# A change to a kernel

A Trainium2 kernel in raw Bass. Each change is traced through the code before it is run; then its result is given, and at the end why.

## The inputs

From the reference program:

~~~python
D_MODEL = 1024
BATCH = 1
SEQ = 1024
DEPTH = 1
N_MEM = 256
RET_HEADS = 4
RET_DV = D_MODEL // 2 // RET_HEADS
RET_DK = RET_DV // 2
RET_QK_W = RET_HEADS * RET_DK
RET_V_W = RET_HEADS * RET_DV
DIFF_HEADS = 4
DIFF_DH = D_MODEL // 2 // DIFF_HEADS // 2
DIFF_DV = 2 * DIFF_DH
DIFF_QK_W = DIFF_HEADS * 2 * DIFF_DH
DIFF_V_W = DIFF_HEADS * DIFF_DV
MIX_W = RET_V_W + DIFF_V_W
IN_COLS = 2 * RET_QK_W + 2 * RET_V_W + 2 * DIFF_QK_W + DIFF_V_W
XATTN_HEADS = 4
XATTN_DH = D_MODEL // XATTN_HEADS
D_FF = ((8 * D_MODEL // 3 + 127) // 128) * 128
RET_CHUNK = 128
Q_BLOCK = 128
ROPE_BASE = 10000.0
EPS = 1e-6
CHUNK = 64
N_MIXERS = 2
N_POOL_LAYERS = (DEPTH + N_MIXERS - 1) // N_MIXERS
N_GLA_LAYERS = DEPTH // N_MIXERS
POOL_WIDTH = D_MODEL
POOL_WINDOWS = (2, 4, 8, 16)
POOL_GROUPS = len(POOL_WINDOWS)
POOL_GROUP_DIM = POOL_WIDTH // POOL_GROUPS
GLA_HEADS = 4
GLA_KEY_WIDTH = D_MODEL // 2
GLA_VALUE_WIDTH = D_MODEL
GLA_HEAD_K = GLA_KEY_WIDTH // GLA_HEADS
def setup_inputs(seed=0):
    out = dict(first_inputs(seed))
    for name, value in second_inputs(seed + 1).items():
        if name != "x":
            out[name + "_2"] = value
    return out
def setup_inputs(seed=0):
    import zlib
    import numpy as np
    out = dict(_drawn_inputs(seed))
    spreads = {}
    factors = {'ffn1_norm': 4.518,
     'ret_out_norm': 7.858,
     'diff_lq1': 7.277,
     'diff_lk1': 8.0,
     'diff_out_norm': 5.625,
     'xattn_norm': 8.0,
     'mem_norm': 8.0,
     'ffn2_norm': 7.998,
     'norm_w_2': 4.281,
     'pool_group_b_2': 5.313,
     'final_norm_w_2': 7.99,
     'diff_lq2': 8.0,
     'diff_lk2': 8.0}
    for name, (base, spread) in spreads.items():
        noise = np.random.default_rng([zlib.crc32(name.encode()), seed]).standard_normal(out[name].shape)
        drawn = base * np.exp(spread * noise) if base else spread * noise
        out[name] = __import__('jax').numpy.asarray(drawn.astype(out[name].dtype))
    for name, factor in factors.items():
        out[name] = (out[name] * factor).astype(out[name].dtype)
    return out
~~~

## The kernel

This version passes the check below. Parts that the changes do not touch are left out, as marked.

~~~python
from contextlib import ExitStack
import numpy as np
import concourse.bass as bass
from concourse import mybir
ALU = mybir.AluOpType
ACT = mybir.ActivationFunctionType
AX = mybir.AxisListType
F32 = mybir.dt.float32
F32R = mybir.dt.float32r
P = 128
S = 1024
D = 1024
KT = D // P
TT = S // P
# ... lines 15 to 17 left out
M = 256
MT = M // P
H = 4
EPS = 1e-6
LAMBDA_INIT = 0.2
DIFF_SCALE = 0.125
XATTN_SCALE = 0.0625
# ... lines 25 to 27 left out
C_ID, C_MASK, C_ONES, C_DECAY, C_ZETA, C_XI, C_XI2, C_GCH, C_INV, C_COLS = (
# ... lines 29 to 52 left out
def plan():
    at, n, u = {}, 0, 0
# ... lines 55 to 68 left out
        at[name] = (n, u)
# ... lines 70 to 73 left out
def build(nc, a, consts, rot, spill, out):
    at = plan()
    N = {k: v[0] for k, v in at.items()}
    U = {k: v[1] for k, v in at.items()}
    UNITS = U["end"]
    R_XT, R_FFN1, R_WOUT, R_WO, R_FFN2 = 0, 8, 16, 24, 32
    with ExitStack() as ctx:
        sem = lambda name: ctx.enter_context(nc.semaphore(name))
# ... lines 82 to 86 left out
        def over(name, shape, dt, offset):
            return nc.alloc_sbuf_tensor_at(name, shape, dt, offset=offset)
        K1 = 1024
        a_xt = base[0]
        xt = here("xt", [P, KT, S])
        a_r0 = base[0]
# ... lines 93 to 97 left out
        PAD = 16
        t1, t2, t3 = (here(f"t{i}", [P, PAD + S]) for i in (1, 2, 3))
        T1, T2, T3 = (t[:, PAD:PAD + S] for t in (t1, t2, t3))
        a_acc = base[0]
        acc, rstd, acc2, rfin = here("acc", [P, S]), here("rstd", [P, S]), here("acc2", [P, S]), here("rfin", [P, S])
        cst = here("cst", [P, C_COLS])
# ... lines 104 to 109 left out
        ident, ones = cst[:, C_ID:C_ID + P], cst[:, C_ONES:C_ONES + P]
        xin = over("xin", [P, TT, D], F32, a_r1)
        grow = over("grow", [P, P], F32, a_r1 + 32 * K1)
        lrow = over("lrow", [P, 4, 64], F32, a_r1 + 33 * K1)
        pa = over("pa", [P, 16, S], F32, a_r1)
        pb = over("pb", [P, 8, S], F32, a_xt)
        pa_f, pb_f = pa[:].rearrange("p t n -> p (t n)"), pb[:].rearrange("p t n -> p (t n)")
# ... lines 117 to 137 stand in the diff
        turned, raw_out = acc2, rfin
        e = ((T1, T2), (acc[:], rstd[:]))
        memh, meml, kxh, kxl = (over(nm, [P, KT, M], F32R, a_r0 + 8 * K1 * i) for i, nm in enumerate(("memh", "meml", "kxh", "kxl")))
        vxh, vxl = (over(nm, [P, MT, D], F32R, w0 + 8 * K1 * i) for i, nm in enumerate(("vxh", "vxl")))
        vf = over("vf", [P, KT, M], F32, a_acc + 8 * K1)
        memr = over("memr", [P, MT, D], F32, a_acc + 8 * K1)
        qsh, qsl = (over(nm, [P, 2, KT, P], F32R, w0 + 16 * K1 + 8 * K1 * i) for i, nm in enumerate(("qsh", "qsl")))
        pxh, pxl = (over(nm, [P, 2, KT, P], F32R, a_r0 + 8 * K1 * i) for i, nm in enumerate(("pxh", "pxl")))
        ex = (T1, T2)
        outrow = (T1, T2)
        fgain, frow = acc, acc2
        ps = ctx.enter_context(nc.psum_tensor("ps", [P, 4, S], F32))
        bank = lambda b: ps[:, b // 2, (b % 2) * 512:(b % 2) * 512 + 512]
        s_cst, s_vec, s_lrow, s_x, s_rot, s_mem, s_frow = map(sem, ("s_cst", "s_vec", "s_lrow", "s_x", "s_rot", "s_mem", "s_frow"))
        s_raw = [sem("s_raw0"), sem("s_raw1")]
        s_whi, s_wlo = sem("s_whi"), sem("s_wlo")
        s_mm, s_evac = sem("s_mm"), sem("s_evac")
        s_stat, s_ms = sem("s_stat"), sem("s_ms")
        s_setup_act, s_setup_dve, s_lam = sem("s_setup_act"), sem("s_setup_dve"), sem("s_lam")
        s_sqrt, s_rstd, s_sq2, s_acc2 = map(sem, ("s_sqrt", "s_rstd", "s_sq2", "s_acc2"))
        s_ahi, s_alo, s_sq, s_acc = sem("s_ahi"), sem("s_alo"), sem("s_sq"), sem("s_acc")
        s_silu, s_h, s_hhi, s_hlo = sem("s_silu"), sem("s_h"), sem("s_hhi"), sem("s_hlo")
        s_spill, s_reload = sem("s_spill"), sem("s_reload")
        s_dve, s_pool = sem("s_dve"), sem("s_pool")
        s_out = [sem("s_out0"), sem("s_out1")]
        (s_sg, s_rotd, s_qkh, s_qkl, s_vtr, s_ktr, s_vh, s_vl, s_kz, s_kzh, s_kzl, s_inner, s_inf, s_inh,
         s_inl, s_kv, s_r, s_rh, s_rl, s_o, s_rsq, s_rms, s_rroot, s_on, s_ytr, s_y) = map(sem, (
             "s_sg", "s_rotd", "s_qkh", "s_qkl", "s_vtr", "s_ktr", "s_vh", "s_vl", "s_kz", "s_kzh", "s_kzl",
             "s_inner", "s_inf", "s_inh", "s_inl", "s_kv", "s_r", "s_rh", "s_rl", "s_o", "s_rsq", "s_rms",
             "s_rroot", "s_on", "s_ytr", "s_y"))
        (s_dqh, s_dql, s_vt, s_dvtr, s_dvh, s_dvl, s_s, s_nm, s_exp, s_a, s_t, s_pth, s_ptl, s_pv, s_dsq,
# ... lines 169 to 174 stand in the diff
        (s_msq, s_mms, s_mroot, s_mn, s_mhi, s_mlo, s_khi, s_klo, s_vf, s_vxh, s_vxl, s_qh, s_ql, s_xs, s_xnm,
         s_xe, s_xn, s_xt, s_xph, s_xpl, s_xpv, s_xy, s_xyl, s_qc) = map(sem, (
             "s_msq", "s_mms", "s_mroot", "s_mn", "s_mhi", "s_mlo", "s_khi", "s_klo", "s_vf", "s_vxh", "s_vxl",
             "s_qh", "s_ql", "s_xs", "s_xnm", "s_xe", "s_xn", "s_xt", "s_xph", "s_xpl", "s_xpv", "s_xy", "s_xyl", "s_qc"))
        s_pd, s_phi, s_plo, s_psilu, s_pq, s_yy, s_fsq, s_fms, s_froot, s_fo = map(sem, (
            "s_pd", "s_phi", "s_plo", "s_psilu", "s_pq", "s_yy", "s_fsq", "s_fms", "s_froot", "s_fo"))
        def weights(name):
            return a[name].rearrange("l (k p) n -> p (l k) n", p=P)
        def landed(u):
            rotary = max(0, min(2, (u - U["win"]) // 2 + 1))
            return 16 * (u // 2 + 1 + (H - 1) * rotary)
        block = ctx.enter_context(nc.Block())
        @block.sync
        def _(sp):
            sp.dma_start(cst[:], consts).then_inc(s_cst, 16)
            xv = a["x"].rearrange("b (t p) d -> p (b t) d", p=P)
            for t in range(0, TT, 2):
                sp.dma_start(xin[:, t:t + 2], xv[:, t:t + 2]).then_inc(s_x, 16)
            def load(u, j, src, kn=KT, first=False):
                if not first:
                    sp.wait_ge(s_wlo, u - 1)
                sp.dma_start(raw[:, j, 0:kn], src).then_inc(s_raw[j], 16)
            def ffn(f, first):
                wg, wu = weights(f + "_w_gate"), weights(f + "_w_up")
                wd = weights(f + "_w_down")
                for c, (t0, k) in enumerate(CHUNKS):
# ... lines 201 to 210 left out
                    with sp.Fori(0, 2) as i:
                        for j in range(4):
                            load(u + 4 * i + j, j % 2, wd[:, t0:t0 + k, bass.ds(i * (4 * P) + j * P, P)], k)
            def project(u, w, count, col0=0):
                with sp.Fori(0, count // 4) as i:
                    for j in range(4):
                        load(u + 4 * i + j, j % 2, w[:, :, bass.ds(i * (4 * P) + (col0 + j * P), P)])
            ffn("ffn1", True)
            win = weights("w_in")
            for j in range(4):
                sp.wait_ge(s_wlo, U["win"] + j - 1)
                for h in range(H):
                    col = (j // 2) * 256 + 64 * h + 32 * (j % 2)
# ... lines 224 to 236 stand in the diff
            sp.dma_start(memr[:], a["mem"].rearrange("b (t p) d -> p (b t) d", p=P)).then_inc(s_mem, 16)
            project_units("wout", weights("w_out"), range(2, KT))
            project(U["wq"], weights("xattn_wq"), KT)
            project(U["wkv"], weights("xattn_wkv"), 2 * KT)
            project(U["wo"], weights("xattn_wo"), KT)
            ffn("ffn2", False)
            win2 = weights("pool_in_w_2")
            project(U["pool_u"], win2, KT)
            wg2 = a["pool_group_w_2"].rearrange("l g (k p) n -> p (l g) k n", p=P)
            for g in range(4):
                u = U["pool_g"] + 4 * g
# ... lines 248 to 251 left out
                if g == 0:
                    sp.wait_ge(s_stat, 6)
                    sp.dma_start(frow[0:1, :], a["final_norm_w_2"].rearrange("(o d) -> o d", o=1)).then_inc(s_frow, 16)
            project(U["pool_out"], weights("pool_out_w_2"), KT)
            for t in range(TT):
                sp.wait_ge(s_evac, N["final"] + t + 1)
                sp.dma_start(out[0, t * P:(t + 1) * P, :], outrow[t % 2]).then_inc(s_out[t % 2], 16)
            for j in range(2):
                sp.wait_ge(s_out[j], 16 * TT // 2)
        @block.tensor
        def _(pe):
# ... lines 263 to 266 left out
            def product(out_ap, pairs, first=True, last=True):
                for i, (lhs, rhs) in enumerate(pairs):
                    mm = pe.matmul(out_ap, lhs, rhs, start=first and i == 0, stop=last and i == len(pairs) - 1,
                                   skip_group_check=True)
                return mm
            def unit(n, u, j, slot, rh, rl, kts=range(KT), cols=S, ready=None):
# ... lines 273 to 284 left out
                mm.then_inc(s_mm, 1)
# ... lines 286 to 310 left out
            def ffn(f, rh, rl, hh, hl, r, pairs0):
                pairs = pairs0
# ... lines 313 to 321 left out
            pe.transpose(ps[:, 0, 0:G_ROWS], grow[0:G_ROWS, :], cst[0:G_ROWS, C_ID:C_ID + G_ROWS])
            pe.wait_ge(s_lam, 1)
            pe.matmul(ps[:, 0, 512:514], cst[0:1, C_ONES:C_ONES + P], small[0:1, 4:6], start=True, stop=True).then_inc(s_mm, 1)
            for m in range(KT):
                n = N["xt"] + m
                slot_free(n)
                for t in range(TT):
                    if m == 0 and t == 0:
                        pe.wait_ge(s_x, 16 * TT // 2)
                    mm = pe.transpose(ps[:, n % 4, t * P:(t + 1) * P], xin[:, t, m * P:(m + 1) * P], ident)
                mm.then_inc(s_mm, 1)
# ... lines 333 to 339 stand in the diff
                for h in range(H):
                    mm = pe.transpose(bank(4)[:, h * P:(h + 1) * P], vc[:, h], ident)
                mm.then_inc(s_vtr, 1)
# ... lines 343 to 384 stand in the diff
                if not first:
                    pe.wait_ge(s_y, i)
# ... lines 387 to 401 stand in the diff
            def scores(i, t, c):
                g = 8 * i + t
                w = (t + 1) * P
                rows = slice(64 * c, 64 * c + 64)
                pe.wait_ge(s_exp, 2 * g + c + 1)
                for c0 in range(0, w, 512):
                    c1 = min(c0 + 512, w)
                    product(ps[:, c, c0:c1], [(qq[rows, t * P:w], kk[rows, c0:c1])
                                              for qq, kk in ((dqh, dkh), (dqh, dkl), (dql, dkh))], last=False)
# ... lines 411 to 432 left out
            def turn_output(i, half, last=False):
                if half == 0:
                    pe.wait_ge(s_don, i + 1)
                pe.wait_ge(s_oadd, 8 * i + (12 if not last else 10) + half * (not last))
# ... lines 437 to 563 left out
        def _(act):
# ... lines 565 to 569 left out
            def loop_step(n0, u0, i, j):
                act.wait_ge(s_mm, 4 * i + (n0 + j + 1))
                act.wait_ge(s_raw[j % 2], 32 * i + landed(u0 + j + 2))
                act.activation(w_hi[:, j % 2], raw[:, j % 2], ACT.Copy).then_inc(s_whi, 1)
# ... lines 574 to 584 left out
            def root():
                roots[0] += 1
                act.wait_ge(s_ms, roots[0])
                act.activation(T2, T1, ACT.Sqrt).then_inc(s_sqrt, 1)
            def ffn(f, hh, pairs0, residual):
                pairs = pairs0
                hh_f = hh[:].rearrange("p t n -> p (t n)")
                for c, (t0, k) in enumerate(CHUNKS):
                    n0, u0 = N[f"{f}_up{c}"], U[f"{f}_up{c}"]
                    def up(i, opens=False):
                        for q in range(2):
# ... lines 596 to 599 left out
                            act.activation(T2, T1, ACT.Silu).then_inc(s_silu, 1)
                            loop_step(n0, u0, i, 2 * q + 1)
                            act.wait_ge(s_h, 2 * i + (pairs + q + 1))
                            act.wait_ge(s_rstd, 1)
                            act.activation(hh_f[:, bass.ds(i * (2 * S) + q * S, S)], T1, ACT.Copy).then_inc(s_hhi, 1)
# ... lines 605 to 624 left out
            act.dma_start(grow[G_RET:G_RET + H, :], a["ret_out_norm"].rearrange("l h p -> (l h) p")).then_inc(s_vec, 16)
            act.dma_start(grow[G_DIFF:G_DIFF + H, :], a["diff_out_norm"].rearrange("l h p -> (l h) p")).then_inc(s_vec, 16)
# ... lines 627 to 630 left out
            act.activation(mask_r[:], cst[:, C_MASK:C_MASK + P], ACT.Copy).then_inc(s_setup_act, 1)
            act.wait_ge(s_dve, 2)
            act.activation(small[0:1, 2:4], small[0:1, 0:2], ACT.Exp).then_inc(s_setup_act, 1)
            for u in range(2):
                act.wait_ge(s_raw[u], 16)
                act.activation(w_hi[:, u], raw[:, u], ACT.Copy).then_inc(s_whi, 1)
            act.wait_ge(s_evac, 1)
            for m in range(KT):
                n = N["xt"] + m
                act.wait_ge(s_mm, n + 1)
                act.activation(r0h[:, m], ps[:, n % 4], ACT.Copy, scale=gain[:, G_FFN1 + m:G_FFN1 + m + 1]).then_inc(s_ahi, 1)
                if m >= 2:
                    act.wait_ge(s_acc, m - 1)
                act.activation((T2, T3)[m % 2], ps[:, n % 4], ACT.Square).then_inc(s_sq, 1)
                act.activation(xt[:, m], ps[:, n % 4], ACT.Copy).then_inc(s_evac, 1)
            ffn("ffn1", r1h, 0, lambda n, m: split_residual(n, R_FFN1, m, r0h, gain[:, G_MIX:G_MIX + KT]))
            for j in range(4):
# ... lines 648 to 692 stand in the diff
                w = (t + 1) * P
                act.wait_ge(s_nm, 2 * (8 * i + t) + c + 1)
                act.wait_ge(s_t, 8 * i + t + 1)
                col = 2 * (t % 2) + c
                act.activation(e[t % 2][c][:, 0:w], ps[:, c, 0:w], ACT.Exp, bias=small[:, 16 + col:17 + col],
                               scale=DIFF_SCALE, accum_out=small[:, 20 + col:21 + col]).then_inc(s_exp, 1)
            def square_output(i):
                act.wait_ge(s_oadd, 8 * i + TT + 2)
                act.activation(turned[:], raw_out[:], ACT.Square).then_inc(s_dsq, 1)
# ... lines 702 to 704 left out
            def split_weights(g, t, reused):
# ... lines 706 to 708 left out
                act.activation(pth[:, t % 4, 0:t + 1].rearrange("p t n -> p (t n)"), ps[:, 2, 0:(t + 1) * P], ACT.Copy).then_inc(s_pth, 1)
            def head(i, first):
# ... lines 711 to 716 left out
                act.activation(dqh[:], q, ACT.Copy).then_inc(s_dqh, 1)
                act.activation(dkh[:], k, ACT.Copy).then_inc(s_dqh, 1)
# ... lines 719 to 726 left out
                act.activation(dv[:, :, 0], ps[:, 2].rearrange("p (t n) -> p t n", t=TT), ACT.Copy).then_inc(s_dvh, 1)
# ... lines 728 to 742 left out
            def split_output(count, src, xh, g=None):
                for k in range(KT):
                    scale = g[:, k:k + 1] if g is not None else 1.0
                    act.activation(xh[:, k], src[:, k], ACT.Copy, scale=scale).then_inc(s_yhi, 1)
            act.wait_ge(s_dy, 2 * H)
            split_output(0, y, r1h, ygain)
            act.wait_ge(s_mem, 16)
            for t in range(MT):
                act.activation((T3, T2)[t], memr[:, t], ACT.Square, accum_out=small[:, t:t + 1]).then_inc(s_msq, 1)
# ... lines 752 to 780 left out
            def xexp(i, par, first):
# ... lines 782 to 784 left out
                for h in range(H):
                    ins = act.activation(ex[par][:, h * M:(h + 1) * M], ps[:, 3 * par, h * M:(h + 1) * M], ACT.Exp, scale=XATTN_SCALE,
# ... lines 787 to 846 left out
        def _(dve):
# ... lines 848 to 858 left out
            def loop_step(n0, u0, i, j):
                dve.wait_ge(s_whi, 4 * i + (u0 + j + 3))
                dve.tensor_tensor(w_lo[:, j % 2], raw[:, j % 2], w_hi[:, j % 2].bitcast(F32), ALU.subtract).then_inc(s_wlo, 1)
                dve.wait_ge(s_wlo, 4 * i + (u0 + j + 3))
                dve.wait_ge(s_mm, 4 * i + (n0 + j + 1))
# ... lines 864 to 888 left out
            def ffn(f, hh, hl, pairs0, split):
                pairs = pairs0
                hh_f, hl_f = (t[:].rearrange("p t n -> p (t n)") for t in (hh, hl))
                xt_f = xt[:].rearrange("p t n -> p (t n)")
                for c, (t0, k) in enumerate(CHUNKS):
# ... lines 894 to 914 left out
                    if c < len(CHUNKS) - 1:
                        with dve.Fori(0, 2) as i:
                            for j in range(4):
# ... lines 918 to 920 left out
                                dve.scalar_tensor_tensor(out=xt_f[:, at_m], in0=ps[:, (n0 + j) % 4], scalar=0.5, in1=xt_f[:, at_m],
                                                         op0=ALU.mult, op1=ALU.add).then_inc(s_evac, 1)
# ... lines 923 to 936 left out
            for c in (4, 5):
                ins = dve.tensor_scalar(small[0:1, c:c + 1], small[0:1, 6:7], -LAMBDA_INIT, None, ALU.add)
                if c == 4:
                    link(ins)
            ins.then_inc(s_lam, 1)
            dve.wait_ge(s_mm, 1)
# ... lines 943 to 947 left out
            for u in range(2):
                dve.wait_ge(s_whi, u + 1)
                dve.tensor_tensor(w_lo[:, u], raw[:, u], w_hi[:, u].bitcast(F32), ALU.subtract).then_inc(s_wlo, 1)
            for m in range(KT):
                dve.wait_ge(s_evac, N["xt"] + m + 1)
                dve.scalar_tensor_tensor(out=r0l[:, m], in0=xt[:, m], scalar=gain[:, G_FFN1 + m:G_FFN1 + m + 1],
                                         in1=r0h[:, m].bitcast(F32), op0=ALU.mult, op1=ALU.subtract).then_inc(s_alo, 1)
                if m == 0:
                    dve.tensor_copy(acc[:], T2).then_inc(s_acc, 1)
                else:
                    dve.wait_ge(s_acc, m)
                    dve.tensor_tensor(acc[:], acc[:], (T2, T3)[m % 2], ALU.add).then_inc(s_acc, 1)
            ffn("ffn1", r1h, r1l, 0, lambda m: split_residual(R_FFN1, m, r0h, r0l, gain[:, G_MIX:G_MIX + KT]))
            for j in range(4):
                step(N["win"] + j, U["win"] + j, j % 2)
                if j == 0:
                    factors(N["win"], rstd)
                dve.tensor_tensor(pa[:, j], ps[:, (N["win"] + j) % 4], rstd[:], ALU.mult).then_inc(s_evac, 1)
            for dst, begin, count, first in ((pa_f, 1, 16, 0), (pb_f, 0, 8, 16)):
                if first == 16:
                    dve.wait_ge(s_spill, 16)
                with dve.Fori(begin, count // 4) as i:
                    for j in range(4):
                        loop_step(N["win"] + first, U["win"] + first, i, j)
                        dve.tensor_tensor(dst[:, bass.ds(i * (4 * S) + j * S, S)], ps[:, (N["win"] + first + j) % 4], rstd[:],
# ... lines 973 to 1008 stand in the diff
                dve.wait_ge(s_ra, 4 * i + 1)
# ... lines 1010 to 1042 stand in the diff
                col = 2 * (t % 2) + c
                dve.wait_ge(s_s, k + 1)
                dve.tensor_reduce(small[:, 52 + c:53 + c], ps[:, c, 0:(t + 1) * P], AX.X, ALU.max).then_inc(s_mx, 1)
                dve.wait_ge(s_mx, k + 1)
                dve.tensor_scalar(small[:, 16 + col:17 + col], small[:, 52 + c:53 + c], -DIFF_SCALE, None, ALU.mult).then_inc(s_nm, 1)
            def combine(i, t):
# ... lines 1049 to 1058 left out
                dve.scalar_tensor_tensor(out=e1, in0=e1, scalar=small[:, 50:51], in1=e0, op0=ALU.mult, op1=ALU.add).then_inc(s_a, 1)
# ... lines 1060 to 1062 left out
            def split_weights(g, t):
                dve.wait_ge(s_pth, g + 1)
                dve.tensor_tensor(ptl[:, t % 4, 0:t + 1].rearrange("p t n -> p (t n)"), ps[:, 2, 0:(t + 1) * P],
                                  pth[:, t % 4, 0:t + 1].rearrange("p t n -> p (t n)").bitcast(F32), ALU.subtract).then_inc(s_ptl, 1)
            def add_output(g, t):
# ... lines 1068 to 1072 left out
                dve.tensor_tensor(raw_out[:, at_t], raw_out[:, at_t], o[:, 0:P], ALU.add).then_inc(s_oadd, 1)
            def mean_square(i):
                dve.wait_ge(s_dsq, i + 1)
                dve.tensor_reduce(small[:, 40:48], turned[:].rearrange("p (t n) -> p t n", t=TT), AX.X, ALU.add).then_inc(s_dn, 1)
# ... lines 1077 to 1080 left out
                dve.tensor_scalar(small[:, 24:32], small[:, 40:48], EPS, None, ALU.add).then_inc(s_dms, 1)
            def normalize_output(i):
# ... lines 1083 to 1087 left out
                dve.tensor_tensor(turned[:].rearrange("p (t n) -> p t n", t=TT), raw_out[:].rearrange("p (t n) -> p t n", t=TT),
                                  small[:, 40:48].unsqueeze(2).to_broadcast([P, TT, P]), ALU.mult).then_inc(s_don, 1)
                dve.wait_ge(s_don, i + 1)
            def keep_output(i, half, at):
                dve.wait_ge(s_dytr, 2 * i + half + 1)
                dve.tensor_copy(y_f[:, at], bank(7 - half)).then_inc(s_dy, 1)
            def head(i, first):
                q, k, v = (bass.ds(i * S + c * S, S) if not first else slice(c * S, (c + 1) * S) for c in (12, 0, 4))
                dve.tensor_copy(T3, pb_f[:, v]).then_inc(s_vt, 1)
# ... lines 1097 to 1099 left out
                dve.tensor_tensor(dkl[:], pb_f[:, k], dkh[:].bitcast(F32), ALU.subtract).then_inc(s_dql, 1)
# ... lines 1101 to 1153 left out
            for t in range(MT):
                ins = dve.tensor_scalar(memr[:, t], memr[:, t], small[:, 6 + t:7 + t], None, ALU.mult)
# ... lines 1156 to 1172 left out
            for q in range(2):
                n = N["memt"] + q
                for k in range(4):
                    f = 4 * q + k
                    dve.wait_ge(s_mhi, 4 * q + 4)
                    ins = dve.scalar_tensor_tensor(out=meml[:, f], in0=ps[:, n % 4, k * M:(k + 1) * M], scalar=gain[:, G_MEM + f:G_MEM + f + 1],
# ... lines 1179 to 1237 left out
            def pool_factors():
# ... lines 1239 to 1244 left out
                dve.tensor_scalar(T1, T3, 1.0 / D, EPS, ALU.mult, ALU.add).then_inc(s_ms2, 1)
                inverse(rstd)
                link(dve.tensor_tensor(rstd[:], rstd[:], rfin[:], ALU.mult))
            for t in range(KT):
# ... lines 1249 to 1254 left out
                dve.tensor_tensor(T1, ps[:, n % 4], rstd[:], ALU.mult).then_inc(s_evac, 1)
                dve.wait_ge(s_evac, n + 1)
                src, dst, other = t1, t2, t3
                for k in range(g + 1):
                    sh = 1 << k
                    link(dve.tensor_tensor(dst[:, PAD:], src[:, PAD:], src[:, PAD - sh:PAD - sh + S], ALU.add))
                    src, dst, other = dst, (t3 if dst is t2 else t2), None
# ... lines 1262 to 1266 left out
                dve.tensor_tensor(dst[:, head], small[:, 0:PAD], t1[:, head], ALU.subtract).then_inc(s_pd, 1)
                dve.wait_ge(s_phi, t + 1)
                dve.tensor_tensor(r1l[:, t], dst[:, PAD:], r1h[:, t].bitcast(F32), ALU.subtract).then_inc(s_plo, 1)
            for g in range(4):
                n, u = N["pool_g"] + 4 * g, U["pool_g"] + 4 * g
                for j in range(2):
                    step(n + j, u + j, j)
                    dve.tensor_tensor((T1, T2)[j], ps[:, (n + j) % 4], rstd[:], ALU.mult).then_inc(s_evac, 1)
                for j in range(2):
                    f = 2 * g + j
                    step(n + 2 + j, u + 2 + j, j)
                    dve.tensor_scalar(T3, ps[:, (n + 2 + j) % 4], gain[:, G_PB + f:G_PB + f + 1], gain[:, G_PS + f:G_PS + f + 1],
                                      ALU.add, ALU.mult).then_inc(s_evac, 1)
                    dve.wait_ge(s_evac, n + 3 + j)
                    dve.wait_ge(s_psilu, f + 1)
                    dve.tensor_tensor(T3, T3, (T1, T2)[j], ALU.mult).then_inc(s_yy, 1)
                    dve.wait_ge(s_phi, KT + f + 1)
                    dve.tensor_tensor(r1l[:, f], T3, r1h[:, f].bitcast(F32), ALU.subtract).then_inc(s_plo, 1)
            n = N["fgain"]
            dve.wait_ge(s_mm, n + 1)
            dve.tensor_copy(fgain[:], ps[:, n % 4]).then_inc(s_evac, 1)
            for m in range(KT):
# ... lines 1289 to 1292 left out
                step(n, U["pool_out"] + m, m % 2)
                dve.tensor_tensor(xt[:, m], x1, ps[:, n % 4], ALU.add).then_inc(s_evac, 1)
            for t in range(TT):
                n = N["final"] + t
                dve.wait_ge(s_fsq, t + 1)
                dve.tensor_scalar(small[:, 8 + t:9 + t], small[:, t:t + 1], 1.0 / D, EPS, ALU.mult, ALU.add).then_inc(s_fms, 1)
                dve.wait_ge(s_froot, t + 1)
                link(dve.reciprocal(small[:, 24 + t:25 + t], small[:, 16 + t:17 + t]))
                if t >= 2:
                    dve.wait_ge(s_out[t % 2], 16 * (t // 2))
                dve.scalar_tensor_tensor(out=outrow[t % 2], in0=ps[:, n % 4], scalar=small[:, 24 + t:25 + t], in1=fgain[:],
# ... lines 1304 to 1310 stand in the diff
                if not first:
                    pool.wait_ge(s_qkl, i)
                    pool.wait_ge(s_ktr, i)
                for k, (half, table) in enumerate(((left, cos), (right, sin), (left, sin), (right, cos))):
                    pool.tensor_tensor(rtmp[k], half, table(i), ALU.mult).then_inc(s_pool, 1)
# ... lines 1316 to 1323 stand in the diff
            def query_tile(i, par, at, first):
                if not first:
                    pool.wait_ge(s_xs, i - 1)
                pool.tensor_copy(qsh[:, par], r1h[:, :, at])
                pool.tensor_copy(qsl[:, par], r1l[:, :, at]).then_inc(s_qc, 1)
            pool.wait_ge(s_ql, KT)
            pool.wait_ge(s_mm, N["wq"] + KT)
            query_tile(0, 0, slice(0, P), True)
            query_tile(1, 1, slice(P, 2 * P), True)
            with pool.Fori(1, TT // 2) as i:
                for par in range(2):
# ... lines 1335 to 1353 left out
~~~

## The check

Each version is built for the chip and then run in the instruction-level simulator with its race detector on. The run must end, and the outputs must be finite and agree with the reference within bounds. A version can fail by a data race, a semaphore race, a deadlock, NaN or inf, wrong values, a read of memory that it has not written, or a refusal by the build. The simulator fills memory that was never written with NaN and refuses most reads of bytes that still belong to an earlier tile. The race detector takes semaphore waits and drains, with what follows from them, as order. Queue order serves between TensorE's matmuls and transposes, except in the row-tile case below; on another engine it does not order a compute instruction's write after an earlier compute instruction's read, whatever the distance. It also counts as data races, when nothing orders them, two engines on one PSUM bank and 32-partition quadrant, reads included; two matmuls from different row tiles of one tiling mode into one bank and quadrant; and two Pool instructions in which different Q7 cores both read or both write the same 16 partitions, the cores being counted from each operand's start partition. A wait on an engine's compute instruction covers its earlier compute instructions. Most reads of SBUF or PSUM bytes last written under another tensor's name are refused, padding included.

## Change 1, to the kernel above

~~~diff
--- before.py
+++ after.py
@@ -117,21 +117,19 @@
         y = over("y", [P, 8, S], F32, a_r0)
         y_f = y[:].rearrange("p t n -> p (t n)")
         w0 = a_r0 + 32 * K1
-        rott = over("rott", [P, 2, S], F32, a_acc)
-        qk = over("qk", [P, 4, P], F32, w0 + 8 * K1)
-        qkh, qkl = over("qkh", [P, 4, P], F32R, w0 + 10 * K1), over("qkl", [P, 4, P], F32R, w0 + 12 * K1)
-        vc = over("vc", [P, 4, P], F32, w0 + 14 * K1)
-        rvh, rvl = over("rvh", [P, 4, P], F32R, w0 + 16 * K1), over("rvl", [P, 4, P], F32R, w0 + 18 * K1)
-        kz = over("kz", [P, 2, P], F32, w0 + 20 * K1)
-        kzh, kzl = over("kzh", [P, 2, P], F32R, w0 + 21 * K1), over("kzl", [P, 2, P], F32R, w0 + 22 * K1)
-        inh, inl = over("inh", [P, 4, P], F32R, w0 + 23 * K1), over("inl", [P, 4, P], F32R, w0 + 25 * K1)
-        rs = over("rs", [P, 2, P], F32, w0 + 27 * K1)
-        rsh, rsl = over("rsh", [P, 2, P], F32R, w0 + 28 * K1), over("rsl", [P, 2, P], F32R, w0 + 29 * K1)
-        rtmp_a = over("rtmp_a", [P, 2, 2, P], F32, w0 + 30 * K1)
-        rtmp = [rtmp_a[:, 0], rtmp_a[:, 1]] + [T3[:, c:c + 2 * P].rearrange("p (c n) -> p c n", c=2) for c in (4 * P, 6 * P)]
-        inf = T1[:, 0:512].rearrange("p (h n) -> p h n", h=4)
-        rsq = T2[:, 0:512].rearrange("p (h n) -> p h n", h=4)
-        on = T3[:, 0:512].rearrange("p (h n) -> p h n", h=4)
+        rcos, rsin = T2, T3
+        rtmp = [T1[:, c:c + 2 * P].rearrange("p (c n) -> p c n", c=2) for c in (0, 2 * P, 4 * P, 6 * P)]
+        inf, rsq, on = (t.rearrange("p (h n) -> p h n", h=4) for t in (acc[:, 0:512], acc[:, 512:1024], rstd[:, 0:512]))
+        qk, vc = (acc2[:, c:c + 512].rearrange("p (c n) -> p c n", c=4) for c in (0, 512))
+        w1 = a_r0 + 16 * K1
+        qbh, qbl = over("qbh", [P, 2, 2, H, P], F32R, w1), over("qbl", [P, 2, 2, H, P], F32R, w1 + 8 * K1)
+        rbh, rbl = over("rbh", [P, 2, H, P], F32R, w0), over("rbl", [P, 2, H, P], F32R, w0 + 4 * K1)
+        qkh, qkl = over("qkh", [P, 2, 4, P], F32R, w0 + 8 * K1), over("qkl", [P, 2, 4, P], F32R, w0 + 12 * K1)
+        rvh, rvl = over("rvh", [P, 2, 4, P], F32R, w0 + 16 * K1), over("rvl", [P, 2, 4, P], F32R, w0 + 20 * K1)
+        kz = over("kz", [P, 2, P], F32, w0 + 24 * K1)
+        kzh, kzl = over("kzh", [P, 2, P], F32R, w0 + 25 * K1), over("kzl", [P, 2, P], F32R, w0 + 26 * K1)
+        inh, inl = over("inh", [P, 4, P], F32R, w0 + 27 * K1), over("inl", [P, 4, P], F32R, w0 + 29 * K1)
+        rs = over("rs", [P, 2, P], F32, w0 + 31 * K1)
         dqh, dql, dkh, dkl = (over(nm, [P, S], F32R, w0 + 4 * K1 * i) for i, nm in enumerate(("dqh", "dql", "dkh", "dkl")))
         dv = over("dv", [P, TT, 2, P], F32R, w0 + 16 * K1)
         pth, ptl = (over(nm, [P, 4, TT, P], F32R, a_r1 + 16 * K1 * i) for i, nm in enumerate(("pth", "ptl")))
@@ -169,6 +167,7 @@
          s_dms, s_droot, s_don, s_dytr, s_dy) = map(sem, (
              "s_dqh", "s_dql", "s_vt", "s_dvtr", "s_dvh", "s_dvl", "s_s", "s_nm", "s_exp", "s_a", "s_t",
              "s_pth", "s_ptl", "s_pv", "s_dsq", "s_dms", "s_droot", "s_don", "s_dytr", "s_dy"))
+        s_qb, s_zero, s_zero2 = sem("s_qb"), sem("s_zero"), sem("s_zero2")
         s_oc, s_oadd = sem("s_oc"), sem("s_oadd")
         s_rtile, s_itile, s_ms2, s_ra, s_mx, s_da, s_dn, s_xa = map(sem, ("s_rtile", "s_itile", "s_ms2", "s_ra", "s_mx", "s_da", "s_dn", "s_xa"))
         s_yhi, s_ylo = sem("s_yhi"), sem("s_ylo")
@@ -224,13 +223,14 @@
                     sp.dma_start(raw[:, j % 2, :, 32 * h:32 * h + 32], win[:, :, col:col + 32]).then_inc(s_raw[j % 2], 16)
             sp.wait_ge(s_acc, R_FFN1 + KT)
             sp.dma_start(spill, xt[:]).then_inc(s_spill, 16)
+            sp.wait_ge(s_rstd, 2)
+            sp.dma_start(rcos, rot[:, 0]).then_inc(s_rot, 16)
+            sp.dma_start(rsin, rot[:, 1]).then_inc(s_rot, 16)
             project(U["win"] + 4, win, 20, 4 * P)
             def project_units(name, w, js):
                 for j in js:
                     load(U[name] + j, j % 2, w[:, :, j * P:(j + 1) * P])
             project_units("wout", weights("w_out"), (0, 1))
-            sp.wait_ge(s_evac, N["win"] + 24)
-            sp.dma_start(rott[:], rot).then_inc(s_rot, 16)
             sp.wait_ge(s_dql, H)
             sp.dma_start(xt[:], spill).then_inc(s_reload, 16)
             sp.wait_ge(s_dy, 2 * H)
@@ -333,7 +333,7 @@
             ffn("ffn1", r0h, r0l, r1h, r1l, R_XT, 0)
             opening("win", 24, r0h, r0l, [(acc, s_acc, R_FFN1 + KT)], (s_alo, R_FFN1))
             pe.wait_ge(s_evac, N["win"] + 24)
-            def retention_scores(i, first):
+            def retention_transposes(i, first):
                 pe.wait_ge(s_rotd, i + 1)
                 if not first:
                     pe.wait_ge(s_vl, i)
@@ -343,42 +343,36 @@
                 for c in range(2):
                     mm = pe.transpose(bank(5)[:, c * P:(c + 1) * P], qk[:, 2 + c], ident)
                 mm.then_inc(s_ktr, 1)
-                pe.wait_ge(s_qkl, i + 1)
+            def retention_scores(i, par, first):
+                pe.wait_ge(s_qb, i + 1)
                 if not first:
                     pe.wait_ge(s_inf, i)
-                for h in range(H):
-                    rows = slice(32 * h, 32 * h + 32)
-                    if h >= 2:
-                        pe.wait_ge(s_itile, 2 * i + h - 1)
-                    pairs = [(kk[rows, 2 + c], qq[rows, c]) for c in range(2) for kk, qq in ((qkh, qkh), (qkh, qkl), (qkl, qkh))]
-                    mm = product(bank(h % 2)[:, h // 2 * P:(h // 2 + 1) * P], pairs)
-                    if h < 2:
-                        mm.then_inc(s_itile, 1)
+                block_q = lambda t, c: t[:, par, c].rearrange("p h n -> p (h n)")
+                mm = product(bank(0), [(kk[:, par, 2 + c], block_q(qq, c)) for c in range(2)
+                                       for kk, qq in ((qkh, qbh), (qkh, qbl), (qkl, qbh))])
                 mm.then_inc(s_inner, 1)
-            def retention_output(i, first):
+            def retention_share(i, par, first):
                 pe.wait_ge(s_kzl, i + 1)
-                pe.wait_ge(s_vl, i + 1)
                 if not first:
                     pe.wait_ge(s_r, i)
-                vh, vl = rvh[:].rearrange("p h n -> p (h n)"), rvl[:].rearrange("p h n -> p (h n)")
+                vh, vl = (t[:, par].rearrange("p h n -> p (h n)") for t in (rvh, rvl))
                 for c in range(2):
                     mm = product(bank(2 + c), [(kzh[:, c], vh), (kzh[:, c], vl), (kzl[:, c], vh)])
                 mm.then_inc(s_kv, 1)
+            def retention_output(i, par, first, second=False):
                 pe.wait_ge(s_inl, i + 1)
                 if not first:
                     pe.wait_ge(s_rl, i)
-                    pe.wait_ge(s_on, i)
+                    if not second:
+                        pe.wait_ge(s_on, i - 1)
+                out_bank = bank(1 if par else 6)
                 for h in range(H):
-                    rows = slice(32 * h, 32 * h + 32)
-                    o = bank(6)[:, h * P:(h + 1) * P]
-                    mm = product(o, [(inh[:, h], rvh[:, h]), (inh[:, h], rvl[:, h]), (inl[:, h], rvh[:, h])], last=first)
-                    if not first:
-                        if h > 0:
-                            pe.wait_ge(s_rtile, 3 * (i - 1) + h)
-                        mm = product(o, [(qq[rows, c], rr[rows, c]) for c in range(2)
-                                         for qq, rr in ((qkh, rsh), (qkh, rsl), (qkl, rsh))], first=False)
-                        if h < H - 1:
-                            mm.then_inc(s_rtile, 1)
+                    mm = product(out_bank[:, h * P:(h + 1) * P], [(inh[:, h], rvh[:, par, h]), (inh[:, h], rvl[:, par, h]),
+                                                                  (inl[:, h], rvh[:, par, h])], last=first)
+                if not first:
+                    block_r = lambda t, c: t[:, c].rearrange("p h n -> p (h n)")
+                    mm = product(out_bank, [(qq[:, par, c], block_r(rr, c)) for c in range(2)
+                                            for qq, rr in ((qkh, rbh), (qkh, rbl), (qkl, rbh))], first=False)
                 mm.then_inc(s_o, 1)
             def retention_turn(i, first):
                 pe.wait_ge(s_on, i + 1)
@@ -387,15 +381,26 @@
                 for h in range(H):
                     mm = pe.transpose(bank(7)[:, h * P:(h + 1) * P], on[:, h], ident)
                 mm.then_inc(s_ytr, 1)
-            retention_scores(0, True)
-            retention_output(0, True)
-            retention_scores(1, False)
-            retention_turn(0, True)
-            with pe.Fori(1, TT - 1) as i:
-                retention_output(i, False)
-                retention_scores(i + 1, False)
-                retention_turn(i, False)
-            retention_output(TT - 1, False)
+            def retention_step(i, par, second=False):
+                retention_transposes(i + 1, False)
+                retention_share(i, par, False)
+                retention_output(i, par, False, second)
+                retention_turn(i - 1, second)
+                retention_scores(i + 1, 1 - par, False)
+            retention_transposes(0, True)
+            pe.wait_ge(s_zero, 1)
+            retention_scores(0, 0, True)
+            retention_transposes(1, False)
+            retention_share(0, 0, True)
+            retention_output(0, 0, True)
+            retention_scores(1, 1, False)
+            retention_step(1, 1, True)
+            retention_step(2, 0)
+            with pe.Fori(1, 3) as i:
+                retention_step(2 * i + 1, 1)
+                retention_step(2 * i + 2, 0)
+            retention_output(TT - 1, 1, False)
+            retention_turn(TT - 2, False)
             retention_turn(TT - 1, False)
             pe.wait_ge(s_y, TT)
             pe.sem_inc(s_t, 2)
@@ -648,45 +653,84 @@
                 step(N["win"] + j, U["win"] + j, j % 2)
                 if j == 0:
                     root()
-            with act.Fori(0, 5) as i:
+            with act.Fori(0, 2) as i:
+                for j in range(4):
+                    loop_step(N["win"] + 4, U["win"] + 4, i, j)
+            act.wait_ge(s_evac, N["win"] + 12)
+            act.activation(pa[:, 8:12], pa[:, 8:12], ACT.Silu).then_inc(s_sg, 1)
+            with act.Fori(2, 5) as i:
                 for j in range(4):
                     loop_step(N["win"] + 4, U["win"] + 4, i, j)
             act.wait_ge(s_evac, N["win"] + 24)
-            act.activation(pa[:, 8:12], pa[:, 8:12], ACT.Silu).then_inc(s_sg, 1)
-            def retention_split(i, first):
+            def block_diagonal(dst, src):
+                for h in range(H):
+                    rows = slice(32 * h, 32 * h + 32)
+                    ins = act.activation(dst[rows, :, h], src[rows], ACT.Copy)
+                return ins
+            def queries(i, par, first):
                 act.wait_ge(s_rotd, i + 1)
                 if not first:
+                    act.wait_ge(s_o, i - 1)
+                act.activation(qkh[:, par], qk, ACT.Copy).then_inc(s_qkh, 1)
+                block_diagonal(qbh[:, par], qk[:, 0:2])
+            def low_queries(i, par):
+                act.wait_ge(s_qkl, i + 1)
+                block_diagonal(qbl[:, par], qkl[:, par, 0:2]).then_inc(s_qb, 1)
+            def values(i, par):
+                act.wait_ge(s_vtr, i + 1)
+                act.activation(rvh[:, par], bank(4).rearrange("p (h n) -> p h n", h=4), ACT.Copy).then_inc(s_vh, 1)
+            def keys(i, first):
+                act.wait_ge(s_kz, i + 1)
+                if not first:
+                    act.wait_ge(s_kv, i)
+                act.activation(kzh[:], kz[:], ACT.Copy).then_inc(s_kzh, 1)
+            def split_scores(i, first):
+                act.wait_ge(s_inf, i + 1)
+                if not first:
                     act.wait_ge(s_o, i)
-                act.activation(qkh[:], qk[:], ACT.Copy).then_inc(s_qkh, 1)
-                act.wait_ge(s_vtr, i + 1)
-                act.activation(rvh[:], bank(4).rearrange("p (h n) -> p h n", h=4), ACT.Copy).then_inc(s_vh, 1)
-                act.wait_ge(s_kz, i + 1)
-                act.activation(kzh[:], kz[:], ACT.Copy).then_inc(s_kzh, 1)
-            def retention_scores(i):
-                act.wait_ge(s_inf, i + 1)
                 act.activation(inh[:], inf, ACT.Copy).then_inc(s_inh, 1)
-            def retention_norm(i):
+            def square(i, par):
                 act.wait_ge(s_o, i + 1)
-                act.activation(rsq, bank(6).rearrange("p (h n) -> p h n", h=4), ACT.Square).then_inc(s_rsq, 1)
-            def retention_root(i):
+                act.activation(rsq, bank(1 if par else 6).rearrange("p (h n) -> p h n", h=4), ACT.Square).then_inc(s_rsq, 1)
+            def root_square(i):
                 act.wait_ge(s_rms, i + 1)
                 act.activation(small[:, 8:12], small[:, 4:8], ACT.Sqrt).then_inc(s_rroot, 1)
-            def retention_state(i):
+            def split_state(i):
                 act.wait_ge(s_r, i + 1)
-                act.activation(rsh[:], rs[:], ACT.Copy).then_inc(s_rh, 1)
-            def retention_step(i):
-                retention_norm(i)
-                retention_state(i)
-                retention_split(i + 1, False)
-                retention_root(i)
-                retention_scores(i + 1)
-            retention_split(0, True)
-            retention_scores(0)
-            retention_step(0)
-            with act.Fori(1, TT - 1) as i:
-                retention_step(i)
-            retention_norm(TT - 1)
-            retention_root(TT - 1)
+                act.wait_ge(s_o, i + 1)
+                block_diagonal(rbh[:], rs[:]).then_inc(s_rh, 1)
+            def retention_step(i, par):
+                split_state(i - 1)
+                split_scores(i, False)
+                square(i - 1, 1 - par)
+                queries(i + 1, 1 - par, False)
+                values(i + 1, 1 - par)
+                root_square(i - 1)
+                low_queries(i + 1, 1 - par)
+                keys(i + 1, False)
+            act.wait_ge(s_zero2, 1)
+            queries(0, 0, True)
+            values(0, 0)
+            low_queries(0, 0)
+            keys(0, True)
+            split_scores(0, True)
+            act.wait_ge(s_rotd, 2)
+            act.activation(qkh[:, 1], qk, ACT.Copy).then_inc(s_qkh, 1)
+            block_diagonal(qbh[:, 1], qk[:, 0:2])
+            values(1, 1)
+            low_queries(1, 1)
+            keys(1, False)
+            retention_step(1, 1)
+            retention_step(2, 0)
+            with act.Fori(1, 3) as i:
+                retention_step(2 * i + 1, 1)
+                retention_step(2 * i + 2, 0)
+            split_state(TT - 2)
+            split_scores(TT - 1, False)
+            square(TT - 2, 0)
+            root_square(TT - 2)
+            square(TT - 1, 1)
+            root_square(TT - 1)
             act.wait_ge(s_y, TT)
             act.sem_inc(s_exp, 2)
             def exps(i, t, c):
@@ -973,36 +1017,42 @@
                                           ALU.mult).then_inc(s_evac, 1)
             zeta = cst[:, C_ZETA:C_ZETA + P].unsqueeze(1).to_broadcast([P, 2, P])
             decay = cst[:, C_DECAY:C_DECAY + 4 * P].rearrange("p (h n) -> p h n", h=4)
-            def retention_split(i):
+            def low_queries(i, par):
                 dve.wait_ge(s_qkh, i + 1)
-                dve.tensor_tensor(qkl[:], qk[:], qkh[:].bitcast(F32), ALU.subtract).then_inc(s_qkl, 1)
+                dve.tensor_tensor(qkl[:, par], qk, qkh[:, par].bitcast(F32), ALU.subtract).then_inc(s_qkl, 1)
+            def low_values(i, par):
+                dve.wait_ge(s_vh, i + 1)
+                dve.tensor_tensor(rvl[:, par], bank(4).rearrange("p (h n) -> p h n", h=4), rvh[:, par].bitcast(F32),
+                                  ALU.subtract).then_inc(s_vl, 1)
+            def decayed_keys(i):
                 dve.wait_ge(s_ktr, i + 1)
                 dve.tensor_tensor(kz[:], bank(5)[:, 0:2 * P].rearrange("p (c n) -> p c n", c=2), zeta, ALU.mult).then_inc(s_kz, 1)
-                dve.wait_ge(s_vh, i + 1)
-                dve.tensor_tensor(rvl[:], bank(4).rearrange("p (h n) -> p h n", h=4), rvh[:].bitcast(F32), ALU.subtract).then_inc(s_vl, 1)
+            def low_keys(i):
                 dve.wait_ge(s_kzh, i + 1)
                 dve.tensor_tensor(kzl[:], kz[:], kzh[:].bitcast(F32), ALU.subtract).then_inc(s_kzl, 1)
-            def retention_scores(i):
+            def decayed_scores(i):
                 dve.wait_ge(s_inner, i + 1)
-                scores = ps[:, 0].rearrange("p (b h n) -> p h b n", b=2, h=4)[:, 0:2]
-                dve.tensor_tensor(inf.rearrange("p (h b) n -> p h b n", b=2), scores, decay.rearrange("p (h b) n -> p h b n", b=2),
-                                  ALU.mult).then_inc(s_inf, 1)
+                dve.tensor_tensor(inf, bank(0).rearrange("p (h n) -> p h n", h=4), decay, ALU.mult).then_inc(s_inf, 1)
+            def low_scores(i):
                 dve.wait_ge(s_inh, i + 1)
                 dve.tensor_tensor(inl[:], inf, inh[:].bitcast(F32), ALU.subtract).then_inc(s_inl, 1)
-            def retention_state(i, first):
+            def state(i, first):
                 dve.wait_ge(s_kv, i + 1)
-                for c in range(2):
-                    for h in range(H):
-                        rows, kv = slice(32 * h, 32 * h + 32), bank(2 + c)[32 * h:32 * h + 32, h * P:(h + 1) * P]
-                        if first:
-                            ins = dve.tensor_copy(rs[rows, c], kv)
-                        else:
-                            ins = dve.scalar_tensor_tensor(out=rs[rows, c], in0=rs[rows, c], scalar=cst[rows, C_GCH:C_GCH + 1],
-                                                           in1=kv, op0=ALU.mult, op1=ALU.add)
+                for h in range(H):
+                    rows = slice(32 * h, 32 * h + 32)
+                    kv = ps[rows, 1].rearrange("p (c h n) -> p c h n", c=2, h=4)[:, :, h]
+                    if first:
+                        ins = dve.tensor_copy(rs[rows], kv)
+                    else:
+                        ins = dve.scalar_tensor_tensor(out=rs[rows], in0=rs[rows], scalar=cst[rows, C_GCH:C_GCH + 1],
+                                                       in1=kv, op0=ALU.mult, op1=ALU.add)
                 ins.then_inc(s_r, 1)
-            def split_state(i):
+            def low_state(i):
                 dve.wait_ge(s_rh, i + 1)
-                dve.tensor_tensor(rsl[:], rs[:], rsh[:].bitcast(F32), ALU.subtract).then_inc(s_rl, 1)
+                for h in range(H):
+                    rows = slice(32 * h, 32 * h + 32)
+                    ins = dve.tensor_tensor(rbl[rows, :, h], rs[rows], rbh[rows, :, h].bitcast(F32), ALU.subtract)
+                ins.then_inc(s_rl, 1)
             def mean_squares(i):
                 dve.wait_ge(s_rsq, i + 1)
                 dve.tensor_reduce(small[:, 12:16], rsq, AX.X, ALU.add).then_inc(s_ra, 1)
@@ -1010,33 +1060,62 @@
                 dve.tensor_tensor(small[:, 56:60], small[:, 12:16], cst[:, C_XI2:C_XI2 + 4], ALU.mult).then_inc(s_ra, 1)
                 dve.wait_ge(s_ra, 4 * i + 2)
                 dve.tensor_scalar(small[:, 4:8], small[:, 56:60], EPS, None, ALU.add).then_inc(s_rms, 1)
-            def normalize(i):
+            def normalize(i, par, first=False):
                 dve.wait_ge(s_rroot, i + 1)
                 dve.reciprocal(small[:, 12:16], small[:, 8:12]).then_inc(s_ra, 1)
                 dve.wait_ge(s_ra, 4 * i + 3)
                 dve.tensor_tensor(small[:, 60:64], small[:, 12:16], cst[:, C_XI:C_XI + 4], ALU.mult).then_inc(s_ra, 1)
                 dve.wait_ge(s_ra, 4 * i + 4)
-                dve.tensor_tensor(on, bank(6).rearrange("p (h n) -> p h n", h=4),
+                if not first:
+                    dve.wait_ge(s_ytr, i)
+                dve.tensor_tensor(on, bank(1 if par else 6).rearrange("p (h n) -> p h n", h=4),
                                   small[:, 60:64].unsqueeze(2).to_broadcast([P, 4, P]), ALU.mult).then_inc(s_on, 1)
             def retention_gate(i, at):
                 dve.wait_ge(s_ytr, i + 1)
                 dve.tensor_tensor(y[:, 0:4, at], bank(7).rearrange("p (h n) -> p h n", h=4), pa[:, 8:12, at], ALU.mult).then_inc(s_y, 1)
-            def retention_step(i, at, first):
-                retention_state(i, first)
-                split_state(i)
-                mean_squares(i)
-                retention_split(i + 1)
-                normalize(i)
-                retention_scores(i + 1)
-                retention_gate(i, at)
+            def retention_step(i, par, at, second=False):
+                decayed_scores(i)
+                low_state(i - 1)
+                low_scores(i)
+                mean_squares(i - 1)
+                low_queries(i + 1, 1 - par)
+                low_values(i + 1, 1 - par)
+                decayed_keys(i + 1)
+                normalize(i - 1, 1 - par, second)
+                state(i, False)
+                low_keys(i + 1)
+                retention_gate(i - 1, at)
+            dve.wait_ge(s_mm, N["win"] + 24)
+            dve.memset(qbh[:].bitcast(F32), 0.0)
+            dve.memset(qbl[:].bitcast(F32), 0.0).then_inc(s_zero2, 1)
             dve.wait_ge(s_sg, 1)
-            retention_split(0)
-            retention_scores(0)
-            retention_step(0, slice(0, P), True)
-            with dve.Fori(1, TT - 1) as i:
-                retention_step(i, bass.ds(i * P, P), False)
+            low_queries(0, 0)
+            low_values(0, 0)
+            decayed_keys(0)
+            dve.memset(rbh[:].bitcast(F32), 0.0)
+            dve.memset(rbl[:].bitcast(F32), 0.0).then_inc(s_zero, 1)
+            low_keys(0)
+            decayed_scores(0)
+            low_scores(0)
+            low_queries(1, 1)
+            low_values(1, 1)
+            decayed_keys(1)
+            state(0, True)
+            low_keys(1)
+            dve.wait_ge(s_zero, 1)
+            retention_step(1, 1, slice(0, P), True)
+            retention_step(2, 0, slice(P, 2 * P))
+            with dve.Fori(1, 3) as i:
+                retention_step(2 * i + 1, 1, bass.ds(i * (2 * P), P))
+                retention_step(2 * i + 2, 0, bass.ds(i * (2 * P) + P, P))
+            decayed_scores(TT - 1)
+            low_state(TT - 2)
+            low_scores(TT - 1)
+            mean_squares(TT - 2)
+            normalize(TT - 2, 0)
+            retention_gate(TT - 2, slice((TT - 2) * P, (TT - 1) * P))
             mean_squares(TT - 1)
-            normalize(TT - 1)
+            normalize(TT - 1, 1)
             retention_gate(TT - 1, slice((TT - 1) * P, TT * P))
             def maximum(i, t, c):
                 k = 2 * (8 * i + t) + c
@@ -1304,7 +1383,7 @@
                                          op0=ALU.mult, op1=ALU.mult).then_inc(s_evac, 1)
         @block.gpsimd
         def _(pool):
-            cos, sin = (lambda i, k=k: rott[:, k:k + 1, bass.ds(i * P, P)].to_broadcast([P, 2, P]) for k in range(2))
+            cos, sin = (lambda i, t=t: t[:, bass.ds(i * P, P)].unsqueeze(1).to_broadcast([P, 2, P]) for t in (rcos, rsin))
             def retention_chunk(i, first):
                 at_i = bass.ds(i * P, P)
                 left, right = pa[:, 0:4:2, at_i], pa[:, 1:4:2, at_i]
@@ -1316,8 +1395,9 @@
                 pool.wait_ge(s_pool, 4 * i + 4)
                 pool.tensor_tensor(qk[:, 0:4:2], rtmp[0], rtmp[1], ALU.subtract)
                 pool.tensor_tensor(qk[:, 1:4:2], rtmp[2], rtmp[3], ALU.add)
-                pool.tensor_copy(vc[:], pa[:, 4:8, at_i]).then_inc(s_rotd, 1)
-            pool.wait_ge(s_rot, 16)
+                pool.tensor_copy(vc, pa[:, 4:8, at_i]).then_inc(s_rotd, 1)
+            pool.wait_ge(s_rot, 32)
+            pool.wait_ge(s_evac, N["win"] + 8)
             retention_chunk(0, True)
             with pool.Fori(1, TT) as i:
                 retention_chunk(i, False)
~~~

### Trace

1. The hunks in order.
   - Hunk 1: `rcos`, `rsin` move to T2, T3. `rtmp` takes T1, `inf`/`rsq` take acc, `on` takes rstd, and `qk`/`vc` take acc2. New buffers are `qbh`, `qbl`, `rbh`, `rbl`, with doubled `qkh`, `qkl`, `rvh`, `rvl`.
   - Hunk 2: semaphores `s_qb`, `s_zero`, `s_zero2`.
   - Hunk 3: SP loads the rotary tables after `s_rstd` 2, in two DMAs.
   - Hunks 4 to 6: PE splits transposes, scores, share and output; scores use bank 0 and outputs use banks 6 and 1 by parity.
   - Hunk 7: ACT applies Silu early, builds block-diagonal operands and reorders its steps.
   - Hunks 8 and 9: DVE gets memsets, a strided state update and a new order.
   - Hunks 10 and 11: Pool reads `rcos`/`rsin` and starts after `s_rot` 32 and `s_evac` win+8.

2. Space. From w0 in KiB: rbh 0-4, rbl 4-8, qkh 8-12, qkl 12-16, rvh 16-20, rvl 20-24, kz 24-25, kzh 25-26, kzl 26-27, inh 27-29, inl 29-31, rs 31-32. qbh and qbl (2·2·4·128·4 = 8 KiB each) fill a_r0+16 to +32 KiB. That is the half of `y` holding tiles 4 to 7, while retention writes only `y[:, 0:4]`. There is no overlap inside retention.

3. Can the DMAs into T2 and T3 overtake the statistics? `sp.wait_ge(s_rstd, 2)` precedes both. T2's sqrt output feeds the inverse whose end gives `s_rstd`, and the Square outputs feed `s_acc`, already waited for at `R_FFN1 + KT`. The body of `factors` is left out. Win units 0 to 3 are loaded before the wait, so this wait forms no visible cycle.

4. Silu. After ACT's trips 0 and 1, w_hi exists up to win unit 13. The wait for `N["win"] + 12` needs only unit 11, and pa 0 to 11 are then written. It can be met, and the data is complete.

5. Zeroing. DVE waits `s_mm` win+24 before `memset(qbh...)`, so PE has finished reading the old operand bytes there. ACT waits `s_zero2` before its first write, and PE waits `s_zero` before its scores. Off-diagonal blocks therefore hold zeros under the right names. `rbh` is zeroed before `s_zero`; ACT's first `split_state(0)` waits `s_r` 1, which comes from a later DVE instruction. Closed.

6. The `qk` buffer, a single copy in acc2. Pool writes it in chunk i with `pool.tensor_tensor(qk[:, 0:4:2], ...)` and `qk[:, 1:4:2]`. Its guards are `pool.wait_ge(s_qkl, i)`, `pool.wait_ge(s_ktr, i)` and its own `s_pool`. Readers of chunk i-1 are now:
   - PE's key transposes, covered by `s_ktr`.
   - ACT's `qkh` copy, which increments `s_qkh`.
   - DVE's `qkl` subtract, covered by `s_qkl`.
   - A new one: `block_diagonal(qbh[:, par], qk[:, 0:2])`, four ACT activations placed after the one that carries `s_qkh`.

7. Does any Pool guard cover that new reader? Take chunk 1. Pool needs `s_qkl` ≥ 1 and `s_ktr` ≥ 1.
   - `s_qkl` 1 comes from DVE `low_queries(0)`, which waits `s_qkh` ≥ 1. That increment belongs to the copy before the four activations, so it covers that copy and earlier ACT work only.
   - `s_ktr` 1 comes from `retention_transposes(0, True)`, which waits `s_rotd` 1 and skips `s_vl`.
   - ACT's first later increment is `s_vh` in `values(0, 0)`. It feeds `s_vl` 1, which PE awaits only in `retention_transposes(1)`, after Pool's chunk 1 has produced `s_rotd` 2.

   Pool's write of `qk[:, 0]` and `qk[:, 1]` for chunk 1 is therefore unordered with ACT's reads of the same bytes for chunk 0. Pool's printed body between the waits and the writes is whole: four products and the `s_pool` wait.

8. A middle trip, i = 4. Pool waits `s_qkl` 4 and `s_ktr` 4. `s_ktr` 4 follows PE's `s_vl` 3, hence `s_vh` 3, which covers ACT up to `values(2)`. The block copy for chunk 3 lies after the `s_qkh` 4 activation and before `s_vh` 4. It is uncovered again, and likewise at i = 7. The Trainium skill's architecture page says engines run in parallel and are ordered only through semaphores, so program distance does not help.

9. Bank 5. PE's `retention_transposes(i)` waits `s_rotd` i+1 and `s_vl` i, then writes banks 4 and 5. The old DVE order was `kz` before `rvl`, so `s_vl` covered the bank 5 read. The new order is `low_values`, then `decayed_keys`. For `transposes(1)` the preceding `s_zero` wait covers `decayed_keys(0)`, since that memset is later on DVE. For `transposes(2)`, PE has observed `s_kzl` 1, `s_inl` 1, `s_qb` 2, `s_inf` 1 and `s_vl` 2. None follows `decayed_keys(1)`. `s_rotd` 3 brings only `s_qkl` 2 and `s_ktr` 2. PE's write of bank 5 is thus unordered with DVE's read. The PSUM page names a TensorE write against a VectorE read on one bank and quadrant as a collision.

10. Remaining places.
    - `inf`: `decayed_scores(i)` overwrites acc after `s_inner` i+1. PE's scores for i wait `s_qb` i+1, which ACT issues after `inh` of i-1, so that read is covered.
    - Bank 0: PE waits `s_inf` i.
    - `state`: it writes `rs` after `s_kv`. DVE's `low_state(i-1)` waited `s_rh`, covering ACT's reads of `rs`.
    - Start-up: `s_qb` 1 needs `s_qkl` 1 and `s_vtr` 1, both reachable; `s_zero` needs `s_ktr` 1, reachable. No cycle appears.
    - New partition slices start at 0, 32, 64 and 96, and the PSUM reads belong to DVE and ACT. Whether the builder accepts F32 memsets beneath F32R matmul operands is not settled by the printed lines.

11. Weighing. Two accesses lack order independently of schedule: Pool rewriting `qk` against ACT's block-diagonal read, from chunk 1 on, and PE rewriting bank 5 against `decayed_keys`, from chunk 2 on. The `qk` one is met first. Stale or mixed values would only be a consequence, and no deadlock appears. The forecast is a data race.

Verdict before the run: it fails with a data race (chance of passing: 4 in 100).

### Result

The version failed with a data race.

~~~text
RaceCondition: Single-core race (core 0)
WRITE(acc2_62) without proper synchronization with prior op READ(acc2_62) which is Activation instruction #201, but this WRITE is only synchronized with Activation instructions through #200.
Prior Instruction I-8846 : ACT Activation out=[dt.float32r@qbh_78_set:[[2048, 32], [512, 2], [1, 128]]] in=[dt.float32@acc2_62_set:[[1024, 32], [1, 256]], 0, 1, 0] func=ActivationFunctionType.Copy 
Current Instruction I-13209 :  PL TensorTensor wait:S[s_pool]>=R[Pool_tmp_13206] out=[dt.float32@acc2_62_set:[[1024, 128], [256, 2], [1, 128]]] in=[dt.float32@t1_57_set+16:[[1040, 128], [1, 256]], dt.float32@t1_57_set+272:[[1040, 128], [1, 256]]] op=AluOpType.subtract 
~~~

## Trying a fix

Steps 6 to 8: Pool I-13209 rewrites `acc2` (`qk`) knowing ACT only through #200; #201 is the `qbh` block copy. Step 9: bank 5. Unreported: each head's start in `retention_output` clears the bank's written-bits, so the whole-bank state product overwrites heads 0 to 2.

~~~diff
--- before.py
+++ after.py
@@ -367,11 +367,11 @@
                         pe.wait_ge(s_on, i - 1)
                 out_bank = bank(1 if par else 6)
+                if not first:
+                    block_r = lambda t, c: t[:, c].rearrange("p h n -> p (h n)")
+                    product(out_bank, [(qq[:, par, c], block_r(rr, c)) for c in range(2)
+                                       for qq, rr in ((qkh, rbh), (qkh, rbl), (qkl, rbh))], last=False)
                 for h in range(H):
                     mm = product(out_bank[:, h * P:(h + 1) * P], [(inh[:, h], rvh[:, par, h]), (inh[:, h], rvl[:, par, h]),
-                                                                  (inl[:, h], rvh[:, par, h])], last=first)
-                if not first:
-                    block_r = lambda t, c: t[:, c].rearrange("p h n -> p (h n)")
-                    mm = product(out_bank, [(qq[:, par, c], block_r(rr, c)) for c in range(2)
-                                            for qq, rr in ((qkh, rbh), (qkh, rbl), (qkl, rbh))], first=False)
+                                                                  (inl[:, h], rvh[:, par, h])], first=first)
                 mm.then_inc(s_o, 1)
             def retention_turn(i, first):
@@ -672,6 +672,6 @@
                 if not first:
                     act.wait_ge(s_o, i - 1)
+                block_diagonal(qbh[:, par], qk[:, 0:2])
                 act.activation(qkh[:, par], qk, ACT.Copy).then_inc(s_qkh, 1)
-                block_diagonal(qbh[:, par], qk[:, 0:2])
             def low_queries(i, par):
                 act.wait_ge(s_qkl, i + 1)
@@ -716,6 +716,6 @@
             split_scores(0, True)
             act.wait_ge(s_rotd, 2)
+            block_diagonal(qbh[:, 1], qk[:, 0:2])
             act.activation(qkh[:, 1], qk, ACT.Copy).then_inc(s_qkh, 1)
-            block_diagonal(qbh[:, 1], qk[:, 0:2])
             values(1, 1)
             low_queries(1, 1)
@@ -1080,6 +1080,6 @@
                 mean_squares(i - 1)
                 low_queries(i + 1, 1 - par)
+                decayed_keys(i + 1)
                 low_values(i + 1, 1 - par)
-                decayed_keys(i + 1)
                 normalize(i - 1, 1 - par, second)
                 state(i, False)
@@ -1099,6 +1099,6 @@
             low_scores(0)
             low_queries(1, 1)
+            decayed_keys(1)
             low_values(1, 1)
-            decayed_keys(1)
             state(0, True)
             low_keys(1)
~~~

`s_qkh` now follows the block copies, so `s_qkl` carries them to Pool; `s_vl` now follows the bank 5 read. The state product starts the whole output bank once and the head products add to it. No count changes and no new cycle appears. A remaining risk is another race that the first message hid, likely where the reused statistics buffers meet left-out lines. A pass is the likelier outcome. Chance of passing: 80 in 100.

The patched version passed the check.

The run confirms that the five hunks together pass; none was tested alone, and the patched version was not run on a chip. It cures the `qk` race: `s_qkh` now covers the block copies. DVE's low split of the queries now waits for those copies too. A semaphore of its own on the last copy, awaited by Pool, would also do. Chunk 0 keeps `low_values(0, 0)` before `decayed_keys(0)`; there PE's wait for `s_zero` covers the bank 5 read.

## Why change 1 failed

The deciding rule comes from the check's text: only waits and drains, and what follows from them, give order here, and a wait on an engine's compute instruction covers, of that engine's compute instructions, only that one and earlier ones. Before the change, ACT read `qk` only in the copy that carries `s_qkh`, so `s_qkl` protected it.

A second fault needs the PSUM page: a matmul with `start` clears the `has_written` bits of its whole bank in the quadrants it writes, and one without it overwrites where the bit is clear. Before the change, each head finished its sums before the next head's `start`.

A chip could be harmed too: the architecture page says engines run in parallel and only semaphores order them, so `qbh` could take the next chunk's queries. Not run on a chip.

The trace in hindsight. The forecast of a data race was right. Steps 6 to 8 decided it, and the message confirms their pair.

Step 9's bank 5 race is separate and no run showed it alone. In the patched version `decayed_keys` precedes `low_values` in each step and for chunk 1, so `s_vl` covers the bank 5 read.

Step 11 is false in "from chunk 2 on" for bank 5. Only `retention_transposes(2)` is unordered with the read before it. In DVE's step i, `decayed_keys(i + 1)` comes before `normalize(i - 1)`, which gives `s_on` i. PE waits for that count in `retention_turn(i - 1)`, before `retention_transposes(i + 2)`, so the later reads were covered.

Step 11 is also false in "Stale or mixed values would only be a consequence". The order of the products in `retention_output` is an independent wrong-value fault: the block product adds only to head 3. No run showed it alone. The patched version issues the block product first, with `start`.

Step 3 left `factors` open; step 10 left the F32 memsets open, and the patched version's passing build settles their acceptance.

To carry over. When a change adds a read of a single-copy buffer after the instruction whose increment releases it, check that the next writer's waits cover the new read. When matmul groups sharing a PSUM bank are reordered, check which `start` clears bits before a later accumulation.
